# A change to a kernel

A Trainium2 kernel in raw Bass for eight cores. Each change is traced through the code before it is run; then its result is given, and at the end why.

## The inputs

From the reference program:

~~~python
D_MODEL = 1024
BATCH = 1
SEQ = 16384
DEPTH = 1
DEC_BATCH = 128
DEC_SEQ = 8
PAST_LEN = 16384
N_HEADS = 16
N_KV_HEADS = 4
HEAD_DIM = D_MODEL // N_HEADS
GROUP = N_HEADS // N_KV_HEADS
ATTN_WIDTH = N_HEADS * HEAD_DIM
KV_WIDTH = N_KV_HEADS * HEAD_DIM
WINDOW = 128
BLOCK = 128
ROPE_THETA = 10000.0
CONV_WIDTH = D_MODEL
CONV_K = 3
N_META = 16
EPS = 1e-6
NEG_INF = -1e30
IN_SIZES = (ATTN_WIDTH, KV_WIDTH, KV_WIDTH, ATTN_WIDTH,
            CONV_WIDTH, CONV_WIDTH, CONV_WIDTH, CONV_WIDTH, D_MODEL, D_MODEL)
IN_WIDTH = sum(IN_SIZES)
def setup_inputs(seed: int = 0) -> dict:
    key = jax.random.key(seed)
    ks = jax.random.split(key, 16)
    f32 = jnp.float32
    nrm = lambda k, shape, scale=1.0: jax.random.normal(k, shape, f32) * scale
    return {
        'x_prompt': nrm(ks[0], (BATCH, SEQ, D_MODEL)),
        'x_sample': nrm(ks[1], (DEC_BATCH, DEC_SEQ, D_MODEL)),
        'cache_k': nrm(ks[2], (DEPTH, DEC_BATCH, WINDOW, N_KV_HEADS, HEAD_DIM)),
        'cache_v': nrm(ks[3], (DEPTH, DEC_BATCH, WINDOW, N_KV_HEADS, HEAD_DIM)),
        'state_conv': nrm(ks[4], (DEPTH, DEC_BATCH, CONV_K - 1, CONV_WIDTH)),
        'meta_tokens': nrm(ks[5], (N_META, D_MODEL)),
        'norm_w': 1.0 + nrm(ks[6], (DEPTH, D_MODEL), 0.02),
        'w_in': nrm(ks[7], (DEPTH, D_MODEL, IN_WIDTH), D_MODEL ** -0.5),
        'q_norm_w': 1.0 + nrm(ks[8], (DEPTH, HEAD_DIM), 0.02),
        'k_norm_w': 1.0 + nrm(ks[9], (DEPTH, HEAD_DIM), 0.02),
        'sinks': nrm(ks[10], (DEPTH, N_HEADS)),
        'conv_w': nrm(ks[11], (DEPTH, CONV_K, CONV_WIDTH), CONV_K ** -0.5),
        'w_proj_a': nrm(ks[12], (DEPTH, ATTN_WIDTH, D_MODEL), ATTN_WIDTH ** -0.5),
        'w_proj_b': nrm(ks[13], (DEPTH, CONV_WIDTH, D_MODEL), CONV_WIDTH ** -0.5),
        'w_out': nrm(ks[14], (DEPTH, D_MODEL, D_MODEL), D_MODEL ** -0.5),
    }
~~~

## The kernel

This version passes the check below. Parts that the changes do not touch are left out, as marked.

~~~python
import contextlib
import itertools
import numpy as np
import concourse.bass as bass
import concourse.mybir as mybir
from concourse.bass_utils import run_bass_kernel_spmd
F32 = mybir.dt.float32
BF16 = mybir.dt.bfloat16
AF = mybir.ActivationFunctionType
ALU = mybir.AluOpType
AX = mybir.AxisListType
D = 1024
NCORES = 8
NSEQ = 16
EPS = 1e-6
PAST_LEN = 16384
N_META = 16
IN_W = 8704
OFF = {"q": 0, "k": 1024, "v": 1280, "za": 1536, "b": 2560, "c": 3584, "h": 4608,
       "zb": 5632, "ga": 6656, "gb": 7680}
SAMPLE, HALO, NU = 16, 17, 18
TOK = NU * 128
XU = [SAMPLE, HALO] + list(range(16))
NX = len(XU)
QU = [SAMPLE] + list(range(16))
QITEMS = [("kv", u) for u in XU] + [("q0", u) for u in QU] + [("q1", u) for u in QU]
NQ = len(QITEMS)
QLAG = 4
Q_WEIGHT = {"kv": 1.0, "q0": 2.0, "q1": 2.0}
TILES = [(2048, 128, 130)] + [(t * 512, 512, 512) for t in range(4)]
NB = 8 * len(TILES)
PRE_J, Q_J = 2, 7
ITEMS = [(0, 0), (0, 1), (1, 0), (1, 1)] + [(j, t) for t in range(2, 5) for j in range(PRE_J)]
ITEMS += [(j, t) for j in range(PRE_J, 8) for t in range(5)]
ITEM = {jt: k for k, jt in enumerate(ITEMS)}
K_PRE, K_Q = PRE_J * 5, Q_J * 5
KINDS = ("c", "h", "zb", "b")
STEPS = [(u, gp) for u in [SAMPLE] + list(range(16)) for gp in range(2)]
NS = len(STEPS)
NF = 2 + 32
LEAD = 3
RING = 8
Q_SMALL = 0.6
Q_FULL_TILES = (4 + Q_SMALL) * (Q_J - PRE_J) - 2.2
def fill_of(i):
    f = i + LEAD
    return f if 0 <= f < NF else None
def make_plan():
    plan = []
    due = []
    def add(*ev):
        plan.append(ev)
        for d in list(due):
            d[0] -= 1
            if d[0] <= 0:
                due.remove(d)
                plan.append(d[1])
    def conv(k, e):
        add("B", k, e)
        if k < NB and ITEMS[k][1] == 4:
            due.append([2, ("W", 4 * ITEMS[k][0] + e + RING)])
    def steps():
        for k in range(NB + 1):
            for e in range(4 if k < NB else 3):
                yield k, e
    todo = steps()
    for ch in range(4):
        plan.append(("W", ch))
    after = {(0, e): 2 + e for e in range(4)}
    for t in range(2, 5):
        k = ITEM[1, t - 1]
        for n, ke in enumerate(((k - 1, 2), (k - 1, 3), (k, 0), (k, 1))):
            after[ke] = 2 + 4 * (t - 1) + n
    add("X", 0)
    add("X", 1)
    for k, e in itertools.islice(todo, 4 * K_PRE):
        conv(k, e)
        if (k, e) in after:
            x = after[k, e]
            add("X", x)
            if x == 3:
                plan += [("W", ch) for ch in range(4, RING)]
            if x in (10, 14):
                add("L", "wq%d" % (x // 4 - 2))
    add("L", "masks")
    t, load, full = 0, 0.0, 0
    weight = [Q_WEIGHT[q[0]] for q in QITEMS] + [1.0] * QLAG
    total = sum(weight)
    for k, e in itertools.islice(todo, 4 * (K_Q - K_PRE)):
        conv(k, e)
        full += 0.25 if ITEMS[k][1] else 0.25 * Q_SMALL
        while t < NQ + QLAG and load < total * full / Q_FULL_TILES:
            add("Q", t)
            load += weight[t]
            if t == NX:
                add("L", "wq2")
            elif t == NX + 18:
                add("L", "wza1")
            elif t == NQ:
                add("L", "wza0")
            elif t == NQ + QLAG - 1:
                add("L", "cache")
            t += 1
    done, rest = 0.0, 4 * (NB - K_Q)
    for i in range(-LEAD, NS + 2):
        add("S0", i)
        add("T", i - 2)
        add("F", i)
        add("S1", i)
        if i < 0:
# ... lines 111 to 125 left out
def build_program():
    nc = bass.Bass("TRN2", target_bir_lowering=False)
    def din(name, shape):
        return nc.dram_tensor(name, shape, F32, kind="ExternalInput").ap()
    def dout(name, shape):
        return nc.dram_tensor(name, shape, F32, kind="ExternalOutput").ap()
# ... lines 132 to 159 left out
    BASE = 16512
    R1 = 145600
    R2 = R1 + 13696
    def sb(name, off, shape, dt=F32):
        return nc.alloc_sbuf_tensor_at("s_" + name, shape, dt, offset=BASE + off)
    plan = make_plan()
    with contextlib.ExitStack() as st:
        def sem(name):
            return st.enter_context(nc.semaphore("s_" + name))
        pair = [st.enter_context(nc.psum_tensor("p_pair%d" % i, [128, 2, 512], F32)) for i in range(4)]
        def bank(i):
            return pair[i // 2][:, i % 2, :]
        def bank_bf(i, n):
            return bank(i).bitcast(BF16)[:, 0:n * 128].rearrange("p (a b) -> p a b", b=128)
        def conv_bank(k, e):
            return (6, 7, 0, 1)[e] if k < K_Q else (6, 7, 6, 7)[e]
        XT_BANK, Q_BANK, QT_BANK = (4, 5), (2, 3, 5), 4
        SC, PVO, ZA_BANK, OT_BANK = pair[0], pair[1], 4, 5
        xnT = sb("xnT", 0, [128, 8, TOK], BF16)
        qT = sb("qT", 36864, [128, 8, 2176], BF16)
        obT = sb("obT", 71680, [128, 8, 2176], BF16)
        ident = sb("ident", 106496, [128, 128], BF16)
        masks = sb("masks", 106752, [128, 4, 128], BF16)
        cmask = sb("cmask", 107776, [128, 8], BF16)
        wqk = sb("wqk", 107808, [128, 2, 64])
        esink = sb("esink", 108320, [128, 16])
        esink_s = sb("esink_s", 108384, [128, 4])
        convw = sb("convw", 108416, [128, 8, 3])
        stT = sb("stT", 108512, [128, 128, 2])
        ssx = [sb("ssx%d" % i, 109536 + 32 * i, [128, 1]) for i in range(2)]
        rsx = [sb("rsx%d" % i, 109600 + 32 * i, [128, 1]) for i in range(2)]
        ssq = [sb("ssq%d" % i, 109664 + 32 * i, [128, 8]) for i in range(2)]
        rq = [sb("rq%d" % i, 109728 + 32 * i, [128, 8]) for i in range(2)]
        den = [sb("den%d" % i, 109792 + 32 * i, [128, 8]) for i in range(2)]
        cpo = sb("cpo", 109856, [128, 8, 2])
        convh = sb("convh", 109920, [128, 8, 3])
        KT = sb("KT", 110592, [128, NU, 2, 128], BF16)
        V65 = sb("V65", 119808, [128, NU, 4, 65], BF16)
        ring = [sb("ring%d" % i, 129216 + 2048 * i, [128, 8, 128], BF16) for i in range(RING)]
        xbuf = [sb("xbuf%d" % i, 80384 + 4096 * i, [128, D]) for i in range(4)]
        xnb = [sb("xnb%d" % i, 96768 + 2048 * i, [128, D], BF16) for i in range(2)]
        nwb = sb("nwb", 100864, [128, D])
        cbuf = sb("cbuf", R1, [128, 520])
        ybuf = sb("ybuf", R1 + 2080, [128, 512])
        gbuf = sb("gbuf", R1 + 4128, [128, 512])
        ubuf = [sb("ubuf%d" % i, R1 + 6176 + 2080 * i, [128, 514]) for i in range(3)]
        us = [sb("us%d" % i, R1 + 12416 + 640 * i, [128, 16, 10]) for i in range(2)]
        cso = stT
        wqkv = [sb("wqkv%d" % i, R2 + 8192 * i, [128, 8, 512], BF16) for i in range(2)]
        rot = sb("rot", R2 + 16384, [128, NU, 2, 64])
        QO = R2 + 25600
# ... lines 211 to 220 left out
        za = [sb("za%d" % i, R2 + (32896, 16384)[i], [128, 8, 256]) for i in range(2)]
        za_s = sb("za_s", 102144 if K_Q < NB else 129216 + 6 * 2048, [128, 8, 128])
        PT = [sb("PT%d" % i, R2 + 41088 + 4096 * i, [128, 2, 2, 512], BF16) for i in range(2)]
        th = sb("th", R2 + 49280, [128, 512])
# ... lines 225 to 228 left out
        sgb = [sb("sgb%d" % i, 114688 + 2048 * i, [128, 512]) for i in range(2)]
        m1 = [sb("m1_%d" % i, 118784 + 2048 * i, [128, 512]) for i in range(2)]
        m2 = [sb("m2_%d" % i, 122880 + 2048 * i, [128, 512]) for i in range(2)]
        xo = [sb("xo%d" % i, R1 + 51200 + 4096 * i, [128, D]) for i in range(3)]
        xo += [sb("xo%d" % (i + 3), 4096 * i, [128, D]) for i in range(9)]
        NXO = len(xo)
        d_nw, d_cw, d_const, d_rot, d_id, d_copy = sem("nw_full"), sem("convw_full"), sem("const_full"), sem("rot_full"), sem("id_full"), sem("copied")
        d_x = [sem("x%d_full" % i) for i in range(4)]
        d_wq = [sem("wqkv%d_full" % i) for i in range(3)]
        d_ring = [sem("ring%d_full" % i) for i in range(RING)]
        d_ck, d_mask, d_wza, d_wo = sem("cache_full"), sem("masks_full"), sem("wza_full"), sem("wo_full")
        d_kv = {15: sem("kv15_stored"), SAMPLE: sem("kv16_stored")}
        d_conv = sem("conv_stored")
        d_xo = [sem("xo%d_full" % i) for i in range(NXO)]
        d_y = [sem("y%d_stored" % i) for i in range(NXO)]
        s_xsq, s_xln, s_xrt, s_xn, s_xtr, s_xev = (sem("x_squared"), sem("x_log"), sem("x_rinv"), sem("x_normed"),
                                                   sem("x_turned"), sem("x_evicted"))
        s_qmm, s_sq, s_v, s_vf, s_ssum, s_qln, s_rq = (sem("q_mm"), sem("q_squared"), sem("v_evicted"), sem("v_f32"),
                                                       sem("q_ssum"), sem("q_log"), sem("q_rinv"))
        s_rp, s_rs, s_qn, s_kf, s_qtr, s_qev = (sem("rope_products"), sem("rope_sum"), sem("q_normed"), sem("k_f32"),
                                                sem("q_turned"), sem("q_evicted"))
        s_tab, s_ones = sem("tables_scaled"), sem("ones_done")
        s_b = [sem("%s_mm" % n) for n in KINDS]
        s_cev, s_u, s_y0, s_y1, s_y2, s_y3 = (sem("c_evicted"), sem("u_done"), sem("tap2"), sem("tap1"), sem("tap0"),
                                              sem("conv_b"))
        s_usin, s_car, s_e1, s_e2, s_sz, s_g, s_ob = (sem("state_in"), sem("carried"), sem("zb_exp"), sem("zb_log"),
                                                      sem("zb_sig"), sem("zb_gate"), sem("ob_done"))
        s_cpo, s_cso, s_half = sem("conv_p_out"), sem("conv_s_out"), sem("half_taps")
        s_es, s_sc, s_exp, s_msk, s_pv = sem("esink_done"), sem("scores"), sem("exp"), sem("masked"), sem("pv")
        s_den, s_ri, s_on, s_atr, s_gate = sem("den"), sem("den_inv"), sem("o_normed"), sem("o_turned"), sem("o_gated")
        s_za, s_th, s_zg = sem("za_mm"), sem("za_tanh"), sem("za_gate")
        s_ga, s_pa, s_gb, s_pb = sem("ga_mm"), sem("pa_mm"), sem("gb_mm"), sem("pb_mm")
        s_sa, s_sb, s_m1, s_m2, s_mix = sem("sig_a"), sem("sig_b"), sem("gated_a"), sem("gated_b"), sem("mixed")
        s_o, s_ya = sem("o_mm"), sem("y_added")
        def ucol(u):
            return slice(u * 128, (u + 1) * 128)
        def heads(ap, n):
            return ap[:, 0:n * 64].rearrange("p (h d) -> p h d", d=64)
        def halves(ap):
            return ap.rearrange("p (h t d) -> p h t d", t=2, d=32)
        def products(n):
            return tCS[n % 2][:, :, 0:n_heads(n) * 64]
        def n_heads(n):
            return 4 if QITEMS[n][0] == "kv" else 8
        def next_u(k):
            j, t = ITEMS[k]
            return ubuf[ITEM[j, t + 1] % 3]
        def n_carry(k):
            j, t = ITEMS[k]
            return len([i for i in range(ITEM[j, t - 1] + 1) if ITEMS[i][1] in (1, 2, 3)])
        def sync_program(e):
            def load_x(i):
                if i >= 4:
                    e.wait_ge(s_xn, i - 3)
                e.dma_start(out=xbuf[i % 4][:], in_=xin[XU[i] * 128:(XU[i] + 1) * 128, :]).then_inc(d_x[i % 4], 16)
            load_x(0)
            e.dma_start(out=nwb[:], in_=norm_w.unsqueeze(0).broadcast_to([128, D])).then_inc(d_nw, 16)
# ... lines 286 to 312 left out
            def load_xo(i):
                e.dma_start(out=xo[i % NXO][:], in_=xin[QU[i] * 128:(QU[i] + 1) * 128, :]).then_inc(d_xo[i % NXO], 16)
# ... lines 315 to 334 left out
        def tensor_program(e):
            e.wait_ge(d_id, 16)
            for ev in plan:
                if ev[0] == "X":
                    i = ev[1]
                    e.wait_ge(s_xn, i + 1)
                    if i >= 2:
                        e.wait_ge(s_xev, i - 1)
                    tp = bank_bf(XT_BANK[i % 2], 8)
                    for k in range(8):
                        ins = e.transpose(out=tp[:, k, :], in_=xnb[i % 2][:, k * 128:(k + 1) * 128], identity=ident[:])
                    ins.then_inc(s_xtr, 1)
                elif ev[0] == "B" and ev[1] < NB:
                    _, k, ty = ev
# ... lines 349 to 351 left out
                    if t == 0:
                        e.wait_ge(d_ring[ch % RING], 16 * (ch // RING + 1))
                    if ty == 0:
                        if k < K_PRE:
                            e.wait_ge(s_xev, 2 + 4 * t)
                        if k > 0:
                            e.wait_ge(s_cev, k)
                            if k >= K_Q:
                                e.wait_ge(s_g, k)
                    elif ty == 1:
                        if k > 0:
# ... lines 363 to 365 left out
                    elif ty == 2:
                        if k >= K_Q:
                            e.wait_ge(s_cev, k + 1)
                        elif k > 0:
                            e.wait_ge(s_g, k)
                    else:
                        if k >= K_Q:
# ... lines 373 to 381 left out
                elif ev[0] == "Q":
                    t = ev[1]
                    if t < NQ:
# ... lines 385 to 388 left out
                        if t == 0:
                            e.wait_ge(s_xev, NX)
                        if t >= 3:
                            e.wait_ge(s_rp, t - 2)
                            e.wait_ge(s_ssum, t - 2)
                            e.wait_ge(s_v, min(t - 2, NX))
                        for k in range(8):
                            ins = e.matmul(bank(Q_BANK[t % 3]), lhsT=xnT[:, k, ucol(u)], rhs=wqkv[w % 2][:, k, :],
# ... lines 397 to 407 left out
                elif ev[0] in ("S0", "S1") and 0 <= ev[1] < NS:
                    i, kb = ev[1], int(ev[0][1])
                    u, gp = STEPS[i]
                    if i == 0 and kb == 0:
                        e.wait_ge(d_ck, 32)
                        e.wait_ge(s_g, K_Q)
                        e.wait_ge(s_y3, K_Q)
                        e.wait_ge(s_qev, NQ)
                    else:
# ... lines 417 to 486 left out
            e.wait_ge(s_y3, NB)
            e.wait_ge(s_g, NB)
            e.wait_ge(s_gate, NS)
            for m in range(NB):
                j, (c0, w, _) = m // 5, TILES[m % 5]
                for ty, (s_mm, src) in enumerate(((s_ga, xnT), (s_pa, qT), (s_gb, xnT), (s_pb, obT))):
                    ch = 32 + 4 * j + ty
                    if m % 5 == 0:
                        e.wait_ge(d_ring[ch % RING], 16 * (ch // RING + 1))
                    if m >= 2:
                        if ty == 0:
# ... lines 498 to 505 left out
                    for k in range(8):
                        ins = e.matmul(o, lhsT=ring[ch % RING][:, k, :], rhs=src[:, k, c0:c0 + w],
                                       start=(k == 0), stop=(k == 7))
                    ins.then_inc(s_mm, 1)
# ... lines 510 to 512 left out
                e.wait_ge(s_mix, NB if i > 0 else NB - 4)
                for h in range(2):
                    n = 2 * i + h
                    if n >= 8:
                        e.wait_ge(s_ya, n - 7)
                    for k in range(8):
                        ins = e.matmul(bank(n % 8), lhsT=mixT[:, k, ucol(QU[i])], rhs=wo[:, k, h * 512:(h + 1) * 512],
                                       start=(k == 0), stop=(k == 7))
                    ins.then_inc(s_o, 1)
        def scalar_program(e):
            def square_x(i):
                e.wait_ge(d_x[i % 4], 16 * (i // 4 + 1))
                if i >= 2:
                    e.wait_ge(s_xtr, i - 1)
                    e.wait_ge(s_xn, i - 1)
                e.activation(out=xnb[i % 2][:], in_=xbuf[i % 4][:], func=AF.Square,
                             accum_out=ssx[i % 2][:]).then_inc(s_xsq, 1)
                e.wait_ge(s_xsq, i + 1)
                e.activation(out=rsx[i % 2][:], in_=ssx[i % 2][:], func=AF.Ln, bias=EPS, scale=1.0 / D).then_inc(s_xln, 1)
                e.wait_ge(s_xln, i + 1)
                e.activation(out=rsx[i % 2][:], in_=rsx[i % 2][:], func=AF.Exp, scale=-0.5).then_inc(s_xrt, 1)
            e.preload_act_table_set("natural_log_exp_and_others")
            square_x(0)
            square_x(1)
            for ev in plan:
                if ev[0] == "X":
                    i = ev[1]
                    e.wait_ge(s_xtr, i + 1)
                    e.copy(out=xnT[:, :, ucol(XU[i])], in_=bank_bf(XT_BANK[i % 2], 8)).then_inc(s_xev, 1)
                    if i == 1:
                        square_x(2)
                    if 1 <= i < NX - 2:
                        square_x(i + 2)
                elif ev[0] == "B" and ev[1] < NB and ev[2] == 0:
                    k = ev[1]
                    j, t = ITEMS[k]
                    wh = TILES[t][2]
# ... lines 550 to 556 left out
                        e.wait_ge(s_u, k)
                    e.wait_ge(s_b[0], k + 1)
                    e.copy(out=cbuf[:, 0:wh], in_=bank(conv_bank(k, 0))[:, 0:wh]).then_inc(s_cev, 1)
                elif ev[0] == "B" and ev[1] < NB and ev[2] == 2:
                    k = ev[1]
                    j, t = ITEMS[k]
                    w = TILES[t][1]
                    cw = convw if k < K_Q else convh
                    if k > 0:
                        e.wait_ge(s_ob, k)
                        if ITEMS[k - 1][1] in (1, 2, 3):
                            e.wait_ge(s_y2, k)
                            e.copy(out=next_u(k - 1)[:, 0:2], in_=ubuf[(k - 1) % 3][:, 512:514]).then_inc(s_car, 1)
                    z = bank(conv_bank(k, 2))[:, 0:w]
                    e.wait_ge(s_b[2], k + 1)
                    if k < K_Q:
                        e.activation(out=gbuf[:, 0:w], in_=z, func=AF.Exp, scale=-1.0).then_inc(s_e1, 1)
                        e.wait_ge(s_e1, k + 1)
                        e.activation(out=gbuf[:, 0:w], in_=gbuf[:, 0:w], func=AF.Ln, bias=1.0).then_inc(s_e2, 1)
                        e.wait_ge(s_e2, k + 1)
                    else:
                        e.activation(out=gbuf[:, 0:w], in_=z, func=AF.Tanh, scale=0.5).then_inc(s_sz, 1)
                    e.wait_ge(s_u, k + 1)
                    if k == K_Q:
                        e.wait_ge(s_half, 1)
                    if t == 0:
                        e.activation(out=ybuf[:, 0:128].rearrange("p (s t) -> p s t", t=8), in_=us[j % 2][:, :, 2:10],
                                     func=AF.Copy, scale=cw[:, j, 2:3]).then_inc(s_y0, 1)
                    else:
                        e.activation(out=ybuf[:], in_=ubuf[k % 3][:, 2:514], func=AF.Copy,
                                     scale=cw[:, j, 2:3]).then_inc(s_y0, 1)
                    if k < K_Q:
                        e.activation(out=gbuf[:, 0:w], in_=gbuf[:, 0:w], func=AF.Exp, scale=-1.0).then_inc(s_sz, 1)
                    if t == 0:
                        e.wait_ge(s_usin, j + 1)
                        e.copy(out=cso[:, 16 * j:16 * j + 16, :], in_=us[j % 2][:, :, 8:10]).then_inc(s_cso, 1)
                    elif t == 4:
                        e.copy(out=cpo[:, j, :], in_=ubuf[k % 3][:, 512:514]).then_inc(s_cpo, 1)
                elif ev[0] == "Q":
                    t = ev[1]
                    if t < NQ:
                        n = t
                        kind, u = QITEMS[n]
                        w = n_heads(n) * 64
                        acc = bank(Q_BANK[n % 3])
                        e.wait_ge(s_qmm, n + 1)
                        if n >= 2:
                            e.wait_ge(s_ssum, n - 1)
                        e.activation(out=sq[n % 2][:, 0:w], in_=acc[:, 0:w], func=AF.Square).then_inc(s_sq, 1)
                        if kind == "kv":
                            if n == 0:
                                e.wait_ge(s_ones, 1)
                            if u in (15, SAMPLE):
                                if u == 15:
                                    e.wait_ge(d_kv[SAMPLE], 32 * NSEQ)
                                e.copy(out=vf[:], in_=acc[:, 256:512]).then_inc(s_vf, 1)
# ... lines 613 to 624 left out
                    if 0 <= n < NQ:
                        nh = n_heads(n)
                        e.wait_ge(s_ssum, n + 1)
                        if n >= 2:
                            e.wait_ge(s_qn, n - 1)
                        e.activation(out=rq[n % 2][:, 0:nh], in_=ssq[n % 2][:, 0:nh], func=AF.Ln, bias=EPS,
                                     scale=1.0 / 64).then_inc(s_qln, 1)
                        e.wait_ge(s_qln, n + 1)
                        e.activation(out=rq[n % 2][:, 0:nh], in_=rq[n % 2][:, 0:nh], func=AF.Exp,
                                     scale=-0.5).then_inc(s_rq, 1)
                elif ev == ("S0", -LEAD):
                    e.preload_act_table_set("exp_and_others")
                    e.wait_ge(d_kv[15], 32)
                    e.wait_ge(d_const, 64)
                    e.activation(out=esink[:], in_=esink[:], func=AF.Exp)
                    e.activation(out=esink_s[:], in_=esink_s[:], func=AF.Exp).then_inc(s_es, 1)
                elif ev[0] in ("S0", "S1") and 0 <= ev[1] < NS:
                    i, kb = ev[1], int(ev[0][1])
# ... lines 643 to 654 left out
                elif ev[0] == "F" and fill_of(ev[1]) is not None:
                    f = fill_of(ev[1])
                    e.wait_ge(s_za, f + 1)
                    if f >= 1:
                        e.wait_ge(s_zg, f)
                    e.activation(out=th[:], in_=bank(ZA_BANK), func=AF.Tanh, scale=0.5).then_inc(s_th, 1)
            e.preload_act_table_set("sigmoid_and_others")
            e.wait_ge(s_pv, NS)
            for m in range(NB):
# ... lines 664 to 666 left out
                e.wait_ge(s_ga, m + 1)
                e.activation(out=sga[m % 2][:, 0:w], in_=bank(m % 2)[:, 0:w], func=AF.Sigmoid).then_inc(s_sa, 1)
                if m >= 2:
                    e.wait_ge(s_m2, m - 1)
                e.wait_ge(s_gb, m + 1)
                e.activation(out=sgb[m % 2][:, 0:w], in_=bank(4 + m % 2)[:, 0:w], func=AF.Sigmoid).then_inc(s_sb, 1)
        def vector_program(e):
            def norm_x(i):
                e.wait_ge(s_xrt, i + 1)
                e.scalar_tensor_tensor(out=xnb[i % 2][:], in0=xbuf[i % 4][:], scalar=rsx[i % 2][:, 0:1], in1=nwb[:],
                                       op0=ALU.mult, op1=ALU.mult).then_inc(s_xn, 1)
            def taps_of(k):
                j, t = ITEMS[k]
                if t == 0:
                    return ([us[j % 2][:, :, i:i + 8] for i in range(2)],
                            ybuf[:, 0:128].rearrange("p (s t) -> p s t", t=8))
                return [ubuf[k % 3][:, i:i + 512] for i in range(2)], ybuf[:]
# ... lines 684 to 699 left out
            def taps_w(k):
                return convw if k < K_Q else convh
            def gate_conv(k):
                j, t = ITEMS[k]
                c0, w, _ = TILES[t]
                e.wait_ge(s_y3, k + 1)
                e.wait_ge(s_g, k + 1)
                if k == K_PRE:
                    e.wait_ge(s_xtr, NX)
                elif k == ITEM[5, 0]:
                    e.wait_ge(s_rp, NX)
                elif k == ITEM[7, 1] and K_Q < NB:
                    e.wait_ge(s_gate, 2)
                e.tensor_tensor(out=obT[:, j, c0:c0 + w], in0=ybuf[:, 0:w], in1=gbuf[:, 0:w], op=ALU.mult).then_inc(s_ob, 1)
            def make_u(k):
                j, t = ITEMS[k]
# ... lines 716 to 720 left out
                if t == 0:
                    if k == 0:
                        e.wait_ge(d_cw, 32)
                        e.tensor_scalar(out=convh[:], in0=convw[:], scalar1=0.5, scalar2=None,
                                        op0=ALU.mult).then_inc(s_half, 1)
                    e.tensor_tensor(out=us[j % 2][:, :, 2:10], in0=cbuf[:, 0:128].rearrange("p (s t) -> p s t", t=8),
                                    in1=hp[:, 0:128].rearrange("p (s t) -> p s t", t=8), op=ALU.mult)
                    if k >= 2:
                        e.wait_ge(s_y2, k - 1)
                    e.tensor_tensor(out=next_u(k)[:, 0:2], in0=cbuf[:, 128:130], in1=hp[:, 128:130],
                                    op=ALU.mult).then_inc(s_u, 1)
                else:
                    e.tensor_tensor(out=ubuf[k % 3][:, 2:514], in0=cbuf[:, 0:512], in1=hp, op=ALU.mult).then_inc(s_u, 1)
            def gate_attention(n):
                u, gp = STEPS[n]
                e.wait_ge(s_atr, n + 1)
                if u == SAMPLE:
                    e.wait_ge(s_zg, 2)
                    e.tensor_tensor(
                        out=qT[:, 4 * gp:4 * gp + 4, 2048:2176].rearrange("p c (s t) -> p c s t", t=8),
                        in0=bank(OT_BANK).bitcast(BF16)[:, 0:512].rearrange("p (s c t) -> p c s t", c=4, t=8),
                        in1=za_s[:, 4 * gp:4 * gp + 4, :].rearrange("p c (s t) -> p c s t", t=8),
                        op=ALU.mult).then_inc(s_gate, 1)
                else:
                    half = u // 2
                    e.wait_ge(s_zg, 2 + 4 * half + 4)
                    zc = (u % 2) * 128
                    e.tensor_tensor(out=qT[:, 4 * gp:4 * gp + 4, ucol(u)], in0=bank_bf(OT_BANK, 4),
                                    in1=za[half % 2][:, 4 * gp:4 * gp + 4, zc:zc + 128], op=ALU.mult).then_inc(s_gate, 1)
            def gate_tile(f):
                e.wait_ge(s_th, f + 1)
# ... lines 752 to 762 left out
                e.scalar_tensor_tensor(out=dst, in0=th[:], scalar=1.0, in1=bank(ZA_BANK), op0=ALU.add,
                                       op1=ALU.mult).then_inc(s_zg, 1)
            e.wait_ge(d_nw, 16)
            norm_x(0)
            for ev in plan:
                if ev[0] == "X":
                    if ev[1] + 1 < NX:
                        i = ev[1] + 1
                        if i >= 2:
                            e.wait_ge(s_xtr, i - 1)
                        norm_x(i)
                elif ev[0] == "B":
                    k, ty = ev[1], ev[2]
                    if ty == 0 and k > 0:
# ... lines 777 to 779 left out
                        e.scalar_tensor_tensor(out=yv, in0=tap[0], scalar=taps_w(k)[:, ITEMS[k][0], 0:1], in1=yv,
                                               op0=ALU.mult, op1=ALU.add).then_inc(s_y2, 1)
                    elif ty == 1 and k > 0:
                        k -= 1
# ... lines 784 to 786 left out
                        e.tensor_tensor(out=ybuf[:, 0:w], in0=ybuf[:, 0:w], in1=bank(conv_bank(k, 3))[:, 0:w],
                                        op=ALU.mult).then_inc(s_y3, 1)
                    elif ty == 2:
                        if k > 0:
                            gate_conv(k - 1)
                        if k < NB:
                            make_u(k)
                    elif ty == 3:
                        j, t = ITEMS[k]
                        w = TILES[t][1]
                        tap, yv = taps_of(k)
                        e.wait_ge(s_y0, k + 1)
                        if t == 0:
                            e.wait_ge(s_usin, j + 1)
                        elif t >= 2:
                            e.wait_ge(s_car, n_carry(k))
                        e.scalar_tensor_tensor(out=yv, in0=tap[1], scalar=taps_w(k)[:, j, 1:2], in1=yv, op0=ALU.mult,
                                               op1=ALU.add).then_inc(s_y1, 1)
                        z = bank(conv_bank(k, 2))[:, 0:w]
                        e.wait_ge(s_sz, k + 1)
                        if k < K_Q:
                            e.tensor_tensor(out=gbuf[:, 0:w], in0=gbuf[:, 0:w], in1=z, op=ALU.mult).then_inc(s_g, 1)
                        else:
                            e.scalar_tensor_tensor(out=gbuf[:, 0:w], in0=gbuf[:, 0:w], scalar=1.0, in1=z, op0=ALU.add,
                                                   op1=ALU.mult).then_inc(s_g, 1)
                elif ev[0] == "Q":
                    t = ev[1]
                    if t == 0:
                        e.wait_ge(d_rot, 16)
                        e.wait_ge(d_const, 64)
                        e.wait_ge(s_xtr, NX)
                        e.tensor_tensor(out=tabk[:].rearrange("p u t d -> p (u t) d"),
                                        in0=rot[:].rearrange("p u t d -> p (u t) d"),
                                        in1=wqk[:, 1, :].unsqueeze(1).broadcast_to([128, 2 * NU, 64]),
                                        op=ALU.mult).then_inc(s_tab, 1)
                    elif t == NX - 3:
                        e.wait_ge(s_tab, 1)
                        v = rot[:].rearrange("p u t d -> p (u t) d")
                        e.tensor_tensor(out=v, in0=v, in1=wqk[:, 0, :].unsqueeze(1).broadcast_to([128, 2 * NU, 64]),
                                        op=ALU.mult).then_inc(s_tab, 1)
                    n = t - 1
                    if 0 <= n < NQ:
# ... lines 829 to 832 left out
                        e.tensor_reduce(out=ssq[n % 2][:, 0:nh], in_=heads(sq[n % 2], nh), axis=AX.X,
                                        op=ALU.add).then_inc(s_ssum, 1)
                    n = t - 2
                    if 0 <= n < NQ:
# ... lines 837 to 840 left out
                        e.tensor_tensor(out=halves(qr[n % 3][:, 0:n_heads(n) * 64]), in0=halves(pr[:, 0, :]),
                                        in1=halves(pr[:, 1, :])[:, :, ::-1, :], op=ALU.add).then_inc(s_rs, 1)
                    n = t - 1
                    if 0 <= n < NQ:
                        kind, u = QITEMS[n]
                        nh = n_heads(n)
                        if kind == "kv":
                            e.wait_ge(s_v, n + 1)
                            if n == 0:
                                e.wait_ge(s_tab, 1)
                        elif n == NX:
                            e.wait_ge(s_tab, 2)
                        if n >= 2:
                            e.wait_ge(s_rs, n - 1)
                        tb = (tabk if kind == "kv" else rot)[:, u, :, :]
                        e.tensor_tensor(out=products(n).rearrange("p t (h d) -> p t h d", d=64),
                                        in0=heads(bank(Q_BANK[n % 3]), nh).unsqueeze(1).broadcast_to([128, 2, nh, 64]),
                                        in1=tb.unsqueeze(2).broadcast_to([128, 2, nh, 64]),
                                        op=ALU.mult).then_inc(s_rp, 1)
                    n = t - 3
                    if 0 <= n < NQ:
# ... lines 862 to 868 left out
                        if kind == "kv" and u in (15, SAMPLE):
                            if u == 15:
                                e.wait_ge(d_kv[SAMPLE], 32 * NSEQ)
                            e.tensor_tensor(out=heads(kf, 4), in0=heads(qr[n % 3], 4), in1=r, op=ALU.mult).then_inc(s_kf, 1)
                            e.wait_ge(s_kf, 1 if u == SAMPLE else 2)
                            e.tensor_copy(out=qb[n % 2][:, 0:256], in_=kf[:]).then_inc(s_qn, 1)
                        else:
                            e.tensor_tensor(out=heads(qb[n % 2], nh), in0=heads(qr[n % 3], nh), in1=r,
                                            op=ALU.mult).then_inc(s_qn, 1)
                elif ev[0] == "S0":
                    i = ev[1]
# ... lines 880 to 888 left out
                elif ev[0] == "PV" and 0 <= ev[1] < NS:
# ... lines 890 to 896 left out
                    e.scalar_tensor_tensor(out=dn, in0=es, scalar=2.0, in1=o[:, :, :, 64], op0=ALU.mult,
                                           op1=ALU.add).then_inc(s_den, 1)
                    e.wait_ge(s_den, n + 1)
                    e.reciprocal(out=den[n % 2][:], in_=den[n % 2][:]).then_inc(s_ri, 1)
# ... lines 901 to 903 left out
                    e.tensor_tensor(out=onb[n % 2][:].rearrange("p c (g d) -> p g c d", d=64), in0=o[:, :, :, 0:64],
                                    in1=dn.unsqueeze(3).broadcast_to([128, 2, 4, 64]), op=ALU.mult).then_inc(s_on, 1)
            for m in range(NB):
                j, (c0, w, _) = m // 5, TILES[m % 5]
# ... lines 908 to 910 left out
                if m >= 2:
                    e.wait_ge(s_mix, m - 1)
                e.tensor_tensor(out=m1[b][:, 0:w], in0=sga[b][:, 0:w], in1=bank(2 + b)[:, 0:w], op=ALU.mult).then_inc(s_m1, 1)
                e.wait_ge(s_sb, m + 1)
                e.wait_ge(s_pb, m + 1)
                e.tensor_tensor(out=m2[b][:, 0:w], in0=sgb[b][:, 0:w], in1=bank(6 + b)[:, 0:w], op=ALU.mult).then_inc(s_m2, 1)
                e.wait_ge(s_m1, m + 1)
                e.wait_ge(s_m2, m + 1)
                e.tensor_tensor(out=mixT[:, j, c0:c0 + w], in0=m1[b][:, 0:w], in1=m2[b][:, 0:w], op=ALU.add).then_inc(s_mix, 1)
            for i in range(17):
                e.wait_ge(d_xo[i % NXO], 16 * (i // NXO + 1))
                for h in range(2):
                    n = 2 * i + h
                    xv = xo[i % NXO][:, h * 512:(h + 1) * 512]
                    e.wait_ge(s_o, n + 1)
                    e.tensor_tensor(out=xv, in0=bank(n % 8), in1=xv, op=ALU.add).then_inc(s_ya, 1)
        def gpsimd_program(e):
            def load_w(ch):
                old = ch - RING
                if 0 <= old < 32:
                    e.wait_ge(s_b[old % 4], ITEM[old // 4, 4] + 1)
                elif old >= 32:
                    e.wait_ge((s_ga, s_pa, s_gb, s_pb)[old % 4], 5 * ((old - 32) // 4 + 1))
                if ch in (38, 39) and K_Q == NB:
                    e.wait_ge(s_gate, 2)
                if ch < 4:
                    if ch >= 2:
                        e.wait_ge(s_xn, 1)
                elif ch < RING:
                    e.wait_ge(s_xn, 4)
                src = wb_d[ch] if ch < 32 else wg_d[ch - 32]
                e.dma_start(out=ring[ch % RING][:].rearrange("p k n -> p (k n)"), in_=src).then_inc(d_ring[ch % RING], 16)
            def load_wq(i):
                if i == 2:
                    e.wait_ge(s_qmm, NX)
                else:
                    e.wait_ge(s_xn, (10, 14)[i])
                for h in range(2):
                    e.dma_start(out=wqkv[i % 2][:, 4 * h:4 * h + 4, :],
                                in_=wq_d[i, :, 4 * h:4 * h + 4, :]).then_inc(d_wq[i], 16)
            def load_wza(i):
                e.dma_start(out=wza[i][:].rearrange("p k n -> p (k n)"), in_=wza_d[i]).then_inc(d_wza, 16)
            e.dma_start(out=ident[:], in_=ident_d).then_inc(d_id, 16)
            e.memset(V65[:, :, :, 64:65], 2.0).then_inc(s_ones, 1)
            for ev in plan:
                if ev[0] == "W":
                    load_w(ev[1])
                elif ev[0] == "L" and ev[1][0:2] == "wq":
                    load_wq(int(ev[1][2]))
                elif ev == ("L", "masks"):
                    e.dma_start(out=masks[:], in_=masks_d).then_inc(d_mask, 16)
                    e.dma_start(out=cmask[:], in_=cmask_d).then_inc(d_mask, 16)
                elif ev == ("L", "wza1"):
                    e.wait_ge(s_qmm, NX + 17)
                    for i in range(4, 8):
                        load_wza(i)
                elif ev == ("L", "wza0"):
                    e.wait_ge(s_qmm, NQ)
                    for i in range(4):
                        load_wza(i)
                elif ev == ("L", "cache"):
                    e.wait_ge(s_rs, NQ)
                    e.dma_start(out=ckT[:], in_=ckt_d).then_inc(d_ck, 16)
# ... lines 974 to 984 left out
def _rot(pos):
    inv = np.power(np.float32(10000.0), -np.arange(32, dtype=np.float32) * np.float32(2.0 / 64)).astype(np.float32)
    ang = (pos.reshape(-1, 1).astype(np.float32) * inv[None, :]).astype(np.float32)
    c = np.cos(ang.astype(np.float64)).astype(np.float32)
    s = np.sin(ang.astype(np.float64)).astype(np.float32)
    tab = np.stack([np.concatenate([c, c], 1), np.concatenate([s, -s], 1)], 1)
    return np.ascontiguousarray(tab.reshape(NU, 128, 2, 64).transpose(1, 0, 2, 3))
def _halo_order():
    return np.concatenate([[126, 127], np.arange(126)])
# ... lines 994 to 1013 left out
def _chunks(w, cols):
    w = w[:, cols].reshape(8, 128, len(cols) // 128, 128)
    return np.ascontiguousarray(w.transpose(2, 1, 0, 3)).reshape(-1, 128, 1024)
def _wide(w):
    return np.ascontiguousarray(w.reshape(8, 128, -1).transpose(1, 0, 2))
_PROGRAM = None
# ... lines 1020 to 1069 left out
def kernel(**inputs):
    global _PROGRAM
    in_maps = make_in_maps(**inputs)
    if _PROGRAM is None:
        _PROGRAM = build_program()
# ... lines 1075 to 1088 left out
~~~

## The check

Each version is built for the chip and then run in the instruction-level simulator with its race detector on. The run must end, and the outputs must be finite and agree with the reference within bounds. A version can fail by a data race, a semaphore race, a deadlock, NaN or inf, wrong values, a read of memory that it has not written, or a refusal by the build. The simulator fills memory that was never written with NaN and refuses most reads of bytes that still belong to an earlier tile.

## Change 1, to the kernel above

~~~diff
--- before.py
+++ after.py
@@ -64,14 +64,14 @@
             for e in range(4 if k < NB else 3):
                 yield k, e
     todo = steps()
-    for ch in range(4):
-        plan.append(("W", ch))
+    plan += [("W", 0), ("W", 1)]
     after = {(0, e): 2 + e for e in range(4)}
     for t in range(2, 5):
         k = ITEM[1, t - 1]
         for n, ke in enumerate(((k - 1, 2), (k - 1, 3), (k, 0), (k, 1))):
             after[ke] = 2 + 4 * (t - 1) + n
     add("X", 0)
+    plan += [("W", 2), ("W", 3)]
     add("X", 1)
     for k, e in itertools.islice(todo, 4 * K_PRE):
         conv(k, e)
@@ -191,6 +191,7 @@
         ssq = [sb("ssq%d" % i, 109664 + 32 * i, [128, 8]) for i in range(2)]
         rq = [sb("rq%d" % i, 109728 + 32 * i, [128, 8]) for i in range(2)]
         den = [sb("den%d" % i, 109792 + 32 * i, [128, 8]) for i in range(2)]
+        mhalf = sb("mhalf", 110016, [128, 1])
         cpo = sb("cpo", 109856, [128, 8, 2])
         convh = sb("convh", 109920, [128, 8, 3])
         KT = sb("KT", 110592, [128, NU, 2, 128], BF16)
@@ -241,13 +242,13 @@
         d_conv = sem("conv_stored")
         d_xo = [sem("xo%d_full" % i) for i in range(NXO)]
         d_y = [sem("y%d_stored" % i) for i in range(NXO)]
-        s_xsq, s_xln, s_xrt, s_xn, s_xtr, s_xev = (sem("x_squared"), sem("x_log"), sem("x_rinv"), sem("x_normed"),
+        s_xsq, s_xln, s_xrt, s_xn, s_xtr, s_xev = (sem("x_squared"), sem("x_mean"), sem("x_rinv"), sem("x_normed"),
                                                    sem("x_turned"), sem("x_evicted"))
         s_qmm, s_sq, s_v, s_vf, s_ssum, s_qln, s_rq = (sem("q_mm"), sem("q_squared"), sem("v_evicted"), sem("v_f32"),
                                                        sem("q_ssum"), sem("q_log"), sem("q_rinv"))
         s_rp, s_rs, s_qn, s_kf, s_qtr, s_qev = (sem("rope_products"), sem("rope_sum"), sem("q_normed"), sem("k_f32"),
                                                 sem("q_turned"), sem("q_evicted"))
-        s_tab, s_ones = sem("tables_scaled"), sem("ones_done")
+        s_tab, s_ones, s_mh = sem("tables_scaled"), sem("ones_done"), sem("minus_half")
         s_b = [sem("%s_mm" % n) for n in KINDS]
         s_cev, s_u, s_y0, s_y1, s_y2, s_y3 = (sem("c_evicted"), sem("u_done"), sem("tap2"), sem("tap1"), sem("tap0"),
                                               sem("conv_b"))
@@ -525,13 +526,10 @@
                 if i >= 2:
                     e.wait_ge(s_xtr, i - 1)
                     e.wait_ge(s_xn, i - 1)
-                e.activation(out=xnb[i % 2][:], in_=xbuf[i % 4][:], func=AF.Square,
+                    e.wait_ge(s_xrt, i - 1)
+                e.activation(out=xnb[i % 2][:], in_=xbuf[i % 4][:], func=AF.Square, scale=1.0 / 32,
                              accum_out=ssx[i % 2][:]).then_inc(s_xsq, 1)
-                e.wait_ge(s_xsq, i + 1)
-                e.activation(out=rsx[i % 2][:], in_=ssx[i % 2][:], func=AF.Ln, bias=EPS, scale=1.0 / D).then_inc(s_xln, 1)
-                e.wait_ge(s_xln, i + 1)
-                e.activation(out=rsx[i % 2][:], in_=rsx[i % 2][:], func=AF.Exp, scale=-0.5).then_inc(s_xrt, 1)
-            e.preload_act_table_set("natural_log_exp_and_others")
+            e.preload_act_table_set("silu_and_others")
             square_x(0)
             square_x(1)
             for ev in plan:
@@ -569,11 +567,13 @@
                             e.copy(out=next_u(k - 1)[:, 0:2], in_=ubuf[(k - 1) % 3][:, 512:514]).then_inc(s_car, 1)
                     z = bank(conv_bank(k, 2))[:, 0:w]
                     e.wait_ge(s_b[2], k + 1)
-                    if k < K_Q:
+                    if k < K_PRE:
+                        e.activation(out=gbuf[:, 0:w], in_=z, func=AF.Silu).then_inc(s_g, 1)
+                    elif k < K_Q:
                         e.activation(out=gbuf[:, 0:w], in_=z, func=AF.Exp, scale=-1.0).then_inc(s_e1, 1)
-                        e.wait_ge(s_e1, k + 1)
+                        e.wait_ge(s_e1, k - K_PRE + 1)
                         e.activation(out=gbuf[:, 0:w], in_=gbuf[:, 0:w], func=AF.Ln, bias=1.0).then_inc(s_e2, 1)
-                        e.wait_ge(s_e2, k + 1)
+                        e.wait_ge(s_e2, k - K_PRE + 1)
                     else:
                         e.activation(out=gbuf[:, 0:w], in_=z, func=AF.Tanh, scale=0.5).then_inc(s_sz, 1)
                     e.wait_ge(s_u, k + 1)
@@ -585,7 +585,7 @@
                     else:
                         e.activation(out=ybuf[:], in_=ubuf[k % 3][:, 2:514], func=AF.Copy,
                                      scale=cw[:, j, 2:3]).then_inc(s_y0, 1)
-                    if k < K_Q:
+                    if K_PRE <= k < K_Q:
                         e.activation(out=gbuf[:, 0:w], in_=gbuf[:, 0:w], func=AF.Exp, scale=-1.0).then_inc(s_sz, 1)
                     if t == 0:
                         e.wait_ge(s_usin, j + 1)
@@ -594,6 +594,8 @@
                         e.copy(out=cpo[:, j, :], in_=ubuf[k % 3][:, 512:514]).then_inc(s_cpo, 1)
                 elif ev[0] == "Q":
                     t = ev[1]
+                    if t == 0:
+                        e.preload_act_table_set("natural_log_exp_and_others")
                     if t < NQ:
                         n = t
                         kind, u = QITEMS[n]
@@ -803,10 +805,11 @@
                         e.scalar_tensor_tensor(out=yv, in0=tap[1], scalar=taps_w(k)[:, j, 1:2], in1=yv, op0=ALU.mult,
                                                op1=ALU.add).then_inc(s_y1, 1)
                         z = bank(conv_bank(k, 2))[:, 0:w]
-                        e.wait_ge(s_sz, k + 1)
-                        if k < K_Q:
+                        if k >= K_PRE:
+                            e.wait_ge(s_sz, k - K_PRE + 1)
+                        if K_PRE <= k < K_Q:
                             e.tensor_tensor(out=gbuf[:, 0:w], in0=gbuf[:, 0:w], in1=z, op=ALU.mult).then_inc(s_g, 1)
-                        else:
+                        elif k >= K_Q:
                             e.scalar_tensor_tensor(out=gbuf[:, 0:w], in0=gbuf[:, 0:w], scalar=1.0, in1=z, op0=ALU.add,
                                                    op1=ALU.mult).then_inc(s_g, 1)
                 elif ev[0] == "Q":
@@ -950,11 +953,28 @@
                                 in_=wq_d[i, :, 4 * h:4 * h + 4, :]).then_inc(d_wq[i], 16)
             def load_wza(i):
                 e.dma_start(out=wza[i][:].rearrange("p k n -> p (k n)"), in_=wza_d[i]).then_inc(d_wza, 16)
+            def root_x(i):
+                e.wait_ge(s_xsq, i + 1)
+                if i >= 2:
+                    e.wait_ge(s_xn, i - 1)
+                e.tensor_scalar(out=rsx[i % 2][:], in0=ssx[i % 2][:], scalar1=1.0, scalar2=EPS, op0=ALU.mult,
+                                op1=ALU.add).then_inc(s_xln, 1)
+                e.wait_ge(s_xln, i + 1)
+                e.tensor_tensor(out=rsx[i % 2][:], in0=rsx[i % 2][:], in1=mhalf[:], op=ALU.pow).then_inc(s_xrt, 1)
+            e.memset(mhalf[:], -0.5).then_inc(s_mh, 1)
+            e.wait_ge(s_mh, 1)
             e.dma_start(out=ident[:], in_=ident_d).then_inc(d_id, 16)
             e.memset(V65[:, :, :, 64:65], 2.0).then_inc(s_ones, 1)
             for ev in plan:
                 if ev[0] == "W":
                     load_w(ev[1])
+                elif ev[0] == "X":
+                    if ev[1] <= 1:
+                        root_x(ev[1])
+                    if ev[1] == 1:
+                        root_x(2)
+                    if 1 <= ev[1] < NX - 2:
+                        root_x(ev[1] + 2)
                 elif ev[0] == "L" and ev[1][0:2] == "wq":
                     load_wq(int(ev[1][2]))
                 elif ev == ("L", "masks"):
~~~

### Trace

1. Hunks in order.
 - Plan: W0 and W1 come before X0; W2 and W3 between X0 and X1.
 - New `mhalf` at offset 110016, [128,1] F32.
 - `s_xln` is renamed; new `s_mh`.
 - `square_x` keeps only the Square, with scale 1/32 and a wait on `s_xrt`; the Ln and Exp go; the first table set becomes silu.
 - ScalarE gate: Silu for k < K_PRE, incrementing `s_g`; `s_e1` and `s_e2` are rebased by K_PRE.
 - The late Exp runs only for K_PRE <= k < K_Q.
 - natural_log set is preloaded at Q 0.
 - VectorE: `s_sz` is rebased, and no gate multiply for k < K_PRE.
 - GpSimd: `root_x`, the memset of `mhalf`, X events handled.

2. Space and definition of `mhalf`. `convh` starts at 109920 and takes 8*3*4 = 96 bytes, ending at 110016. `mhalf` takes 110016 to 110020, and `KT` starts at 110592. Lines 211-220 and 225-228 are left out, so a late buffer over these bytes cannot be excluded by sight; the last read of `mhalf` is in `root_x(17)`, before the convolution's later phases. Its writer is `e.memset(mhalf[:], -0.5).then_inc(s_mh, 1)`, followed by `e.wait_ge(s_mh, 1)` on the only engine that reads it.

3. Arithmetic of the norm. Square with scale 1/32 gives x²/1024, and `accum_out` sums 1024 of them, so `ssx` holds the mean square. `root_x` adds EPS and raises to -0.5 in `in1=mhalf[:]`. An all-zero row gives 1e-6 to the -0.5, which is 1000, finite. The previous Ln/Exp pair computed the same value.

4. Legality of `op=ALU.pow` in a GpSimd `tensor_tensor`. All operands are [128,1] F32 in SBUF, so the ban on PSUM for GpSimd is not touched. The Trainium skill does not say whether pow is in that engine's set. No printed line refuses it; it stays as residual doubt.

5. Does GpSimd deadlock at the start? Its stream is W0, W1, X0, W2, W3, X1. X0 runs `root_x(0)`, which needs `s_xsq` 1, given by `square_x(0)` before ScalarE's plan loop. Then `s_xrt` is 1, VectorE's `norm_x(0)` raises `s_xn` to 1, and W2's `e.wait_ge(s_xn, 1)` passes. Under the old order W2 would have come before `root_x(0)` and blocked; the moved plan lines avoid this. X1 runs `root_x(1)` (`s_xsq` 2, from before the loop), then `root_x(2)` and `root_x(3)`. These need squares 2 and 3, issued by ScalarE after its eviction of X1. That eviction needs transpose 1, which needs `s_xn` 2 from `norm_x(1)`, which needs `s_xrt` 2, already produced by `root_x(1)`. No cycle.

6. Middle and last X. At X3 GpSimd runs `root_x(5)`, needing `s_xsq` 6. ScalarE issues `square_x(5)` at its own X3, after waits for `s_xtr` 4, `s_xn` 4 and `s_xrt` 4. `norm_x(3)` sits in VectorE's X2 and uses `root_x(3)` from GpSimd's X1. Before X3 in the plan are B(0,0) and B(0,1), which need only W0 and W1. W4 to W7 follow X3 and wait for `s_xn` 4, satisfied; their first user is k = 2, item (1,0). At X14 `root_x(16)` runs before wq1's wait for `s_xn` 14. X15 runs `root_x(17)`, and X16 and X17 run none, matching 18 squares. W8 onward is due only after tile 4 items, k = 8 and 9, past X17. The sync program's load order is partly left out, but its printed wait `s_xn, i - 3` is unchanged.

7. Are `ssx` and `rsx` reused too early? Square i overwrites `ssx[i%2]`, read by the mean step of root i-2; `e.wait_ge(s_xrt, i - 1)` is reached only after that root finished. Root i overwrites `rsx[i%2]`, read by `norm_x(i-2)`; `s_xn` >= i-1 covers it. The pow reads the mean step's output after `s_xln` i+1. The skill's GPSIMD page warns that consecutive Pool instructions are no barrier between cores; here each dependent pair is separated by a semaphore wait. `norm_x(i)` overwrites `xnb` after Square i through `s_xsq`, then `s_xrt`.

8. `s_g` now has two incrementing engines. ScalarE gives values 1 to 10 for k = 0..9, and VectorE gives 11 onward. Can VectorE's first increment come before ScalarE's tenth and satisfy a wait wrongly? VectorE increments in event (10,3). Before it, in event (10,2), `gate_conv(9)` does `e.wait_ge(s_g, k + 1)` with 10. All ten ScalarE increments therefore precede it. TensorE's wait for `s_g` 10 at (10,2) can only be met by ScalarE. No ambiguity arises.

9. `gbuf` and the z bank under Silu. At k, ScalarE waits for `s_ob` k, so `gate_conv(k-1)` has read `gbuf` and `ybuf`. Silu then writes `gbuf`, and `gate_conv(k)` reads it after `s_g` k+1. Bank 0 holds z; for k < 10 its only reader is now Silu, and TensorE overwrites it at k+1 after `s_g` k+1. VectorE forms a view z in ty 3 but issues nothing on it. Silu of z equals z times sigmoid, the old product, so no multiply is missing.

10. What left with the removed `s_sz` wait at k < 10? VectorE's y1 step still waits for `s_y0`, and `s_u`, `s_y2`, `s_y3` still guard `ubuf` and `ybuf`. TensorE's earlier `s_g` no longer implies VectorE's y1, but that matmul writes only bank 0. Guards for ty 1 and ty 3 lie in left-out lines 363-365 and 373-381; whether any names `s_sz` or `s_e1` is not visible.

11. Rebased counts. k = 10: Exp makes `s_e1` 1 and the wait is 1; `s_e2` 1; the late Exp makes `s_sz` 1 and VectorE waits for 1. k = 34: 25 everywhere. k = 35: Tanh makes `s_sz` 26, and 35-10+1 = 26. k = 39: 30. These agree.

12. Table sets. Silu, Square and copies run under the silu set until Q 0. In the plan, conv(10,0) makes `full` 0.15, positive, and load is 0, so Q 0 is added at once, before (10,2). B(10,0) on ScalarE is a copy only. The natural_log preload therefore precedes the first Exp at (10,2) and the Square of Q 0. The skill's ScalarE page says a function missing from the active set gives wrong results without a fault; no printed Exp or Ln falls in the silu span. Whether Square is in that set is likely as a cheap filler, not printed.

13. Weighing. The new three-engine norm chain is ordered in both directions, the plan move removes the one cycle it could have made, and counts match at k = 10, 34, 35 and 39. The riskiest access is VectorE's read of `gbuf` written by Silu, closed by `e.wait_ge(s_g, k + 1)` in `gate_conv`. The remaining doubts are pow's acceptance on GpSimd and unseen waits. The forecast is a pass.

Verdict before the run: it passes the check (chance of passing: 77 in 100).

### Result

The version passed the check. It also gave the right result on a Trainium2 chip.

## Why change 1 passed

A near version deadlocked:

~~~text
DeadlockException: Deadlock detected!
simulate(): machine quiescent with 5 timeline(s) still parked — deadlock:
  Core 0: DVE waits for PL, PL waits for DVE.
  Core 0: DVE is stuck at I-8136 (EventSemaphore, just before kernel.py:678): s_x_rinv (Sem154) is 0 and must be >= 1. PL I-10507 (TensorTensor, kernel.py:963) would add 1, but comes 7 instructions after I-10500, where PL is stuck; 17 more instructions would add to it.
[cut]
~~~

From that version to this one:

~~~diff
--- before.py
+++ after.py
@@ -65,6 +65,5 @@
                 yield k, e
     todo = steps()
-    for ch in range(4):
-        plan.append(("W", ch))
+    plan += [("W", 0), ("W", 1)]
     after = {(0, e): 2 + e for e in range(4)}
     for t in range(2, 5):
@@ -73,4 +72,5 @@
             after[ke] = 2 + 4 * (t - 1) + n
     add("X", 0)
+    plan += [("W", 2), ("W", 3)]
     add("X", 1)
     for k, e in itertools.islice(todo, 4 * K_PRE):
~~~

The easiest place to break was GpSimd's start. Change 1 moves the root of the norm onto GpSimd, so `s_xrt` now comes from `root_x`, on the engine that also issues the weight loads. `load_w(2)` holds `e.wait_ge(s_xn, 1)`, and `s_xn` is raised by `norm_x(0)`, which first runs `e.wait_ge(s_xrt, i + 1)`. Hence W2 may follow `root_x(0)` but not precede it.

`plan += [("W", 2), ("W", 3)]` after `add("X", 0)` keeps that order. The near version emitted W0 to W3 ahead of X0. GpSimd stopped at I-10500, and the message has DVE waiting for `s_x_rinv` to reach 1 from TensorTensor I-10507, 7 instructions later. The printed code gives that distance: I-10500 is likely W2's wait, then come W2's DMA, W3's wait and DMA, the wait for `s_xsq`, the tensor_scalar, the wait for `s_xln`, and the pow. The "17 more instructions" are the other roots, 18 in all.

In the kernel before the change, ScalarE's Exp raised `s_xrt`, so the same early loads could wait without holding the norm. The deciding rule is from the code: one engine's stream cannot pass a wait that only its own later instruction leads to satisfying. The message confirms it.

The trace in hindsight. The forecast was right. Step 5 decided it: it put `root_x(0)` between W1 and W2, followed `s_xsq`, `s_xrt` and `s_xn`, and said that the old order would have blocked, which is what the near run shows.

The counts recheck: 18 roots, `s_g` 10 before event (10,3), `s_sz` 25, 26 and 30, and `full` 0.15 at Q 0.

The pass settles, for this run, the doubt of step 4 (pow on GpSimd, a guess). For step 12 (Square in the silu set, a guess) it shows only that the values came out right, not which set holds Square. Steps 2 and 10 rested on left-out lines; the run found no fault there. The right result on the chip supports the same points.

To carry over. When a computation is moved onto an engine that also issues loads, check each wait already in that engine's stream ahead of the new instruction, and whether the awaited count depends on that instruction.
